# A change to a kernel

A Trainium2 kernel in raw Bass. Each change is traced through the code before it is run; then its result is given, and at the end why.

## The inputs

From the reference program:

~~~python
D_MODEL = 1024
BATCH = 1
SEQ = 512
DEPTH = 1
N_META = 16
HEAD_DIM = 64
SWA_Q_HEADS = D_MODEL // (2 * HEAD_DIM)
SWA_KV_HEADS = max(SWA_Q_HEADS // 4, 1)
SWA_GROUP = SWA_Q_HEADS // SWA_KV_HEADS
FOX_HEADS = D_MODEL // (2 * HEAD_DIM)
SWA_Q_W = SWA_Q_HEADS * HEAD_DIM
SWA_KV_W = SWA_KV_HEADS * HEAD_DIM
FOX_W = FOX_HEADS * HEAD_DIM
D_MIX = SWA_Q_W + FOX_W
OFF_QA = SWA_Q_W
OFF_KA = OFF_QA + SWA_KV_W
OFF_VA = OFF_KA + SWA_KV_W
OFF_QB = OFF_VA + FOX_W
OFF_KB = OFF_QB + FOX_W
OFF_VB = OFF_KB + FOX_W
D_PROJ = OFF_VB + FOX_HEADS
WINDOW = 128
BLOCK = 128
N_BUCKETS = 32
MAX_DISTANCE = 128
D_FF = -(-8 * D_MODEL // (3 * 256)) * 256
EPS = 1e-6
NEG_INF = -1e30
DEPTH_2 = 2
CONF_WIDTH = 512
CONF_KERNEL = 31
SC_WIDTH = 512
SC_KERNEL = 3
MLA_HEADS = 8
QK_NOPE = 64
QK_ROPE = 32
V_HEAD = 64
Q_LORA = 384
KV_LORA = 256
MLA_WIDTH = MLA_HEADS * V_HEAD
ROPE_THETA = 10000.0
Q_BLOCK = 128
N_BRANCH = 3
LN_EPS = 1e-5
RMS_EPS = 1e-6
ADA_SCALE = 0.5
def setup_inputs(seed=0):
    out = dict(first_inputs(seed))
    for name, value in second_inputs(seed + 1).items():
        if name != "x":
            out[name + "_2"] = value
    return out
def setup_inputs(seed=0):
    import zlib
    import numpy as np
    out = dict(_drawn_inputs(seed))
    spreads = {}
    factors = {'sinks': 8.0,
     'b_ada_2': 4.742,
     'conv_a_w_2': 3.335,
     'conv_a_b_2': 8.0,
     'ln_a_g_2': 8.0,
     'ln_a_b_2': 8.0,
     'w_a_out_2': 3.112,
     'q_norm_g_2': 8.0,
     'kv_norm_g_2': 8.0,
     'w_uq_2': 8.0,
     'w_ukv_2': 5.327,
     'w_c_out_2': 5.282}
    for name, (base, spread) in spreads.items():
        noise = np.random.default_rng([zlib.crc32(name.encode()), seed]).standard_normal(out[name].shape)
        drawn = base * np.exp(spread * noise) if base else spread * noise
        out[name] = __import__('jax').numpy.asarray(drawn.astype(out[name].dtype))
    for name, factor in factors.items():
        out[name] = (out[name] * factor).astype(out[name].dtype)
    return out
~~~

## The kernel

This version passes the check below. Parts that the changes do not touch are left out, as marked.

~~~python
import math
from contextlib import ExitStack
import numpy as np
import concourse.bass as bass
from concourse import mybir
ALU = mybir.AluOpType
ACT = mybir.ActivationFunctionType
AX = mybir.AxisListType
F32 = mybir.dt.float32
F32R = mybir.dt.float32r
I32 = mybir.dt.int32
P = 128
T = 512
NM = 16
D = 1024
KD = D // P
DH = 64
HEADS = 8
FF = 2816
KF = FF // P
NB = T // P
# ... lines 22 to 26 left out
MLA_SCALE = (64 + 32) ** -0.5
# ... lines 28 to 33 left out
S_IN, S_OUT, S_GU, S_DOWN = 0, 9, 13, 35
# ... lines 35 to 43 left out
V_LAG, V_LAB = V_CAB + KC, V_CAB + 2 * KC
# ... lines 45 to 51 left out
class Tally:
    def __init__(self, base=0):
        self.base, self.n = base, 0
    def add(self, k=1):
        self.n += k
    def val(self, extra=0):
        return self.base + (self.n + extra)
class Fills:
    def __init__(self, base0=0, base1=0):
        self.f = [Tally(base0), Tally(base1)]
    def take(self, b):
        self.f[b].add()
        return self.f[b].val()
class Chain:
    def __init__(self, eng, sem, base=0):
        self.eng, self.sem, self.base, self.n = eng, sem, base, 0
# ... lines 68 to 71 left out
    def need(self, mark):
        self.eng.wait_ge(self.sem, self.base + mark)
    def link(self, ins):
        self.need(self.mark(ins))
# ... lines 76 to 79 left out
SQ1, SQ2 = 4 * KD, 5 + 2 * KC + EARLY + KD
SPREADS1 = 4
# ... lines 82 to 100 stand in the diff
        t = i // KD
# ... lines 102 to 111 stand in the diff
        base = (nc.sbuf_base + 31) // 32 * 32
        at = [base]
        def sb_at(name, shape, dt, offset):
            assert offset + 4 * int(np.prod(shape[1:])) <= nc.sbuf_usable_end // 32 * 32, name
            return nc.alloc_sbuf_tensor_at(name, shape, dt, offset=offset)
        def sb(name, shape, dt=F32, offset=None):
            if offset is not None:
                at[0] = offset
            t = sb_at(name, shape, dt, at[0])
            at[0] += (4 * int(np.prod(shape[1:])) + 31) // 32 * 32
            return t
        def sem(name):
            return ctx.enter_context(nc.semaphore(name))
# ... lines 125 to 137 left out
        ident = sb("ident", [P, P])
        ones = sb("ones", [P, P])
        mask = sb("mask", [P, NM + 384 + P])
# ... lines 141 to 144 left out
        eps = sb("eps", [P, 2])
# ... lines 146 to 152 left out
        nmax = sb("nmax", [P, 4])
        rsum = sb("rsum", [P, 4])
        rinv = sb("rinv", [P, 4])
        esink = sb("esink", [P, 4])
# ... lines 157 to 159 left out
        warm = sb("warm", [P, 1])
        lnp = sb("lnp", [P, 4, KD])
        delta, var = rsum, rinv
        R0 = at[0]
        o_qb = at[0]
        Qb = sb("Qb", [P, HEADS, T])
# ... lines 166 to 174 stand in the diff
        oh = [t[:, :] for t in fox_h] + [Xh[:, 4 + i, :] for i in range(4)]
        ol = [t[:, :] for t in fox_l] + [Xl[:, 4 + i, :] for i in range(4)]
        o_b0 = at[0]
# ... lines 178 to 186 stand in the diff
        tabb_hi = sb("tabb_hi", [33, HEADS, P], F32R, offset=o_p)
        o_hot = at[0]
        onehot = sb("onehot", [33, ROW])
        onehot_r = sb_at("onehot_r", [33, ROW], F32R, o_hot)
# ... lines 191 to 201 left out
        sinkb = sb("sinkb", [P, 8])
        nsink = sb("nsink", [P, 8])
        tab = sb("tab", [33, 8])
        ntab = sb("ntab", [33, 8])
# ... lines 206 to 211 stand in the diff
        y = sb("y", [P, KD, T])
        act_h = sb("act_h", [P, 4, T], F32R)
# ... lines 214 to 255 left out
        ps = ctx.enter_context(nc.psum_tensor("ps", [P, 8 * T], F32))
        def bank(b, n=T, p0=0, p1=P, c0=0):
            return ps[p0:p1, b * T + c0:b * T + c0 + n]
        def vec(L, c):
            return vec2[:, bass.ds(L, 1), c]
        B_O, B_ST = 6, 7
# ... lines 262 to 272 left out
        tile_full = sem("tile_full")
        slot_done = sem("slot_done")
        bank_read = [sem("bank_read0"), sem("bank_read1")]
# ... lines 276 to 305 left out
        nsink_done = sem("nsink_done")
        va_copied = sem("va_copied")
# ... lines 308 to 313 stand in the diff
        brow_out = sem("brow_out")
        bias_in = sem("bias_in")
        s_full = sem("s_full")
        max_done = sem("max_done")
        exp_done = sem("exp_done")
        p_done = sem("p_done")
        t_full = sem("t_full")
        pt_done = sem("pt_done")
        pv_done = sem("pv_done")
        o_hi = sem("o_hi")
        o_lo = sem("o_lo")
# ... lines 325 to 358 left out
        def _(sp):
# ... lines 360 to 363 left out
            for g in range(N_SLOTS):
                if g >= NBUF:
                    sp.wait_ge(slot_done, g - NBUF + 1)
# ... lines 367 to 370 left out
            sp.wait_ge(out_done, 64)
        @block.gpsimd
# ... lines 373 to 378 stand in the diff
                pool.dma_start(view, a[src]).then_inc(consts_in, 16)
            pool.dma_start(bfb[:, :], a["b_forget"].partition_broadcast(P)).then_inc(consts_in, 16)
            pool.dma_start(sinkb[:, :], a["sinks"].partition_broadcast(P)).then_inc(consts_in, 16)
            pool.dma_start(pos[:, :], a["positions"].partition_broadcast(P)).then_inc(pos_in, 16)
            def add_up(n, norm, tiles):
# ... lines 384 to 387 left out
                pool.wait_ge(s0, c0)
                pool.wait_ge(s1, c1)
                nc.gpsimd.tensor_tensor(acc[:, :], first, second, ALU.add).then_inc(sq_added, 2)
# ... lines 391 to 394 left out
            def squares(k0, n, ready):
                return [(sq[:, (k0 + j) % 2, :], sq_ready, ready + (j + 1)) for j in range(n)]
            for i in range(2):
                heads = slice(HEADS // 2 * i, HEADS // 2 * (i + 1))
                pool.wait_ge(brow_done, heads.stop)
# ... lines 400 to 405 stand in the diff
            skew(bias0[:, :, 0:NM], ROW_W + P - 1 + P, NM)
            skew(bias0[:, :, NM:NM + P], P - 1 + P, P)
            skew(bias1[:, :, 0:NM], ROW_W + P - 1, NM)
            skew(bias1[:, :, NM:NM + 2 * P], P - 1, 2 * P)
            pool.wait_ge(cum_done, 2)
            pool.wait_ge(rows_out, 1)
            pool.dma_start(Kb[64:65, :, :], cum[:, :]).then_inc(aug_in, 16)
            pool.dma_start(Qb[65:66, :, :], ncum[:, NM:NM + T]).then_inc(aug_in, 16)
            pool.wait_ge(slot_done, S_OW + 1)
# ... lines 415 to 446 left out
        def _(pe):
            def wait_fill(fills, b):
                v = fills.f[b].val()
                if not (isinstance(v, int) and v == 0):
                    pe.wait_ge(bank_read[b], v)
                fills.take(b)
            def mm3(o_, whi, wlo, xhi, xlo, start, stop):
                nc.tensor.matmul(o_, whi, xhi, start=start, stop=False)
                nc.tensor.matmul(o_, whi, xlo, start=False, stop=False)
                return nc.tensor.matmul(o_, wlo, xhi, start=False, stop=stop)
# ... lines 457 to 459 left out
            def split_ready(g, part=3):
                pe.wait_ge(w_lo_done, 4 * g + part + 1)
            def w(g, c0, n=P):
                return w_hi[:, g % NBUF, c0:c0 + n], w_lo[:, g % NBUF, c0:c0 + n]
            def pair_tile(g, j, fills, xwait=None, xh=Xh[:, :, :], xl=Xl[:, :, :]):
                wait_fill(fills, j)
                for k in range(KD):
                    if xwait is not None:
                        pe.wait_ge(*xwait(k))
                    whi, wlo = w(g, k * 2 * P + j * P)
# ... lines 470 to 507 left out
            HALF = (NM + T) // 2
# ... lines 509 to 511 left out
            def keys_tile(g, j, first_row):
                wait_fill(fills, j)
                for k in range(KD):
                    if k == 4:
                        bias_row(first_row)
                    whi, wlo = w(g, k * 2 * P + j * P)
# ... lines 518 to 535 left out
            for k in range(KD):
                pe.wait_ge(lo_done, k + 1)
                split_ready(0, k // 2)
                for j in range(2):
                    whi, wlo = w(0, k * 2 * P + j * P)
# ... lines 541 to 569 left out
            pe.wait_ge(brow_done, HEADS)
            for b in range(2):
                pe.wait_ge(bank_read[b], fills.f[b].val())
            pe.wait_ge(v_read, 1)
            wait_fill(fills, 0)
            for g in (3, 4):
                split_ready(g)
                for t in range(NB):
                    for kk in range(4):
                        k = 4 * (g - 3) + kk
                        whi, wlo = w(g, kk * T, T)
# ... lines 581 to 583 left out
                    if g == 4:
                        last.then_inc(tile_full, 1)
                for kk in range(4):
                    k = 4 * (g - 3) + kk
                    whi, wlo = w(g, kk * T, T)
                    last = mm3(bank(0, T, 0, NM), Xh1[:, k, 0:NM], Xl1[:, k, 0:NM], whi, wlo, k == 0, k == KD - 1)
                last.then_inc(slot_done, 1)
                if g == 3:
# ... lines 592 to 595 left out
                    for t in range(NB):
                        last = nc.tensor.matmul(bank(B_ST, T - P * t, 0, 8, c0=P * t), ls[:, t, :],
                                                cum_tri[:, 0:T - P * t], start=False, stop=t == NB - 1)
                    last.then_inc(cum_full, 1)
            split_ready(5)
# ... lines 601 to 677 stand in the diff
            def dense(until):
                nonlocal done
                for i in range(done, until):
                    tile, k, n, g, j = dense_step(i)
                    if k == 0:
                        split_ready(g)
                        wait_fill(fills, tile % 2)
                    if g < S_OF:
                        whi, wlo = w(g, k * 2 * P + j * P)
                        xh, xl = Xh1[:, k, NM:NM + T], Xl1[:, k, NM:NM + T]
                    else:
                        if tile == Q2_TILES + QA_TILES:
                            pe.wait_ge(o_lo, k + 1)
                        whi, wlo = w(g, k * T + j * P)
                        xh, xl = oh[k], ol[k]
                    last = mm3(bank(tile % 2), whi, wlo, xh, xl, k == 0, k == n - 1)
# ... lines 694 to 708 stand in the diff
            for b in range(2):
                pe.wait_ge(bank_read[b], fills.f[b].val())
# ... lines 711 to 737 stand in the diff
                    pe.wait_ge(lo_done, ready + k + 1)
                    if norm is not None and k == KD - 1:
                        token_sums(norm, (norm + 1) * KD, (), B_ST)
                    for i in range(4):
# ... lines 742 to 745 left out
                        whi, wlo = w(g + i // 2, k * 2 * P + i % 2 * P)
                        last = mm3(bank(b0 + i), whi, wlo, Xh[:, k, :], Xl[:, k, :], k == 0, k == KD - 1)
                        if k == KD - 1:
                            last.then_inc(tile_full if i % 2 == 0 else slot_done, 1)
# ... lines 750 to 758 left out
            for g in range(S_GU + 2, S_DOWN):
                split_ready(g)
                for j in range(2):
                    pe.wait_ge(bank_read[j], fills.f[j].val(-1))
                    fills.take(j)
                    for k in range(KD):
                        whi, wlo = w(g, k * 2 * P + j * P)
                        last = mm3(bank(2 * ((g - S_GU) % 2) + j), whi, wlo, Xh[:, k, :], Xl[:, k, :],
                                   k == 0, k == KD - 1)
                    last.then_inc(tile_full if j == 0 else slot_done, 1)
# ... lines 769 to 775 left out
            def down_slot(q):
                g = S_DOWN + q
                split_ready(g)
                def product(kk, j):
                    r = 2 * (q % 2) + kk
                    whi, wlo = w(g, kk * D + j * P)
# ... lines 782 to 808 left out
            for L in range(LAYERS):
                fills = Fills(FILL1[0] + FILL2 * L, FILL1[1] + FILL2 * L)
                G = SLOTS1 + SLOTS2 * L
# ... lines 812 to 818 left out
                for j in range(2):
                    fills.f[j].add(2)
                    for k in range(KD):
                        whi, wlo = w(G + 2, k * 2 * P + j * P)
# ... lines 823 to 829 left out
                for s in range(2):
# ... lines 831 to 834 left out
                    for j in range(4):
                        wait_fill(fills, j % 2)
                        for k in range(3):
                            whi, wlo = w(g, k * 4 * P + j * P)
# ... lines 839 to 913 left out
                for s in range(4):
                    g = G + (L_WO + s)
                    split_ready(g)
                    for j in range(2):
                        wait_fill(fills, j)
                        for k in range(KD):
# ... lines 920 to 923 left out
                            whi, wlo = w(g, k * 2 * P + j * P)
# ... lines 925 to 951 left out
        def _(sc):
            def act_(o_, i_, f, **kw):
                return nc.scalar.activation(o_, i_, f, **kw)
            def slot_hi(g, part=None):
                if g >= N_SLOTS:
                    return
                sc.wait_ge(w_landed[g % NBUF], 16 * (g // NBUF + 1))
                if g >= NBUF:
                    sc.wait_ge(slot_done, g - NBUF + 1)
                c = slice(0, SLOT) if part is None else slice(part * SLOT // 4, (part + 1) * SLOT // 4)
                last = act_(w_hi[:, g % NBUF, c], w_raw[:, g % NBUF, c], ACT.Copy)
                last.then_inc(w_hi_done, 4 if part is None else 1)
# ... lines 964 to 973 left out
            def full(tf, g, last):
                if last:
                    sc.wait_ge(slot_done, g + 1)
                else:
                    tf.add()
                    sc.wait_ge(tile_full, tf.val())
# ... lines 980 to 985 left out
            def bias_row(hd):
                sc.wait_ge(brow_full, hd + 1)
                act_(brow[:, hd, 0:ROW_W], bank(4, ROW_W), ACT.Copy)
                act_(brow[:, hd, ROW_W:ROW], bank(5, ROW_M), ACT.Copy).then_inc(brow_done, 1)
            def token_root(norm, b):
                sc.wait_ge(sum_full, norm + 1)
                act_(rs[:, :], bank(b, NB), ACT.Sqrt, bias=eps[:, 0:1]).then_inc(rt_done, 1)
            sc.wait_ge(init_done, 1)
            act_(warm[:, :], eps[:, 0:1], ACT.Sqrt)
            for j in range(KD):
                sc.wait_ge(x_in[j // 2], 16)
                square(h[:, j, :], j, j)
                if j == 1:
                    sc.wait_ge(meta_in, 32)
                    act_(sqm[:, :, :], metaT[:, :, :], ACT.Square, scale=D ** -0.5).then_inc(meta_sq, 1)
                    act_(wf_hi[:, :, :], wf[:, :, :], ACT.Copy).then_inc(wf_ready, 1)
                if j == 5:
                    sc.wait_ge(meta_full, 1)
                    act_(Rm[:, :], bank(B_O, NM), ACT.Sqrt, bias=eps[:, 0:1]).then_inc(meta_rt, 1)
            slot_hi(0, 0)
            token_root(0, B_ST)
            for part in range(1, 4):
                slot_hi(0, part)
            for j in range(KD):
                hi(Xh1[:, j, :], j, j, Xf1[:, j, :])
# ... lines 1011 to 1018 stand in the diff
            slot_hi(2)
            sc.wait_ge(logits_full, 1)
            act_(cum[:, 0:HALF], bank(B_O, HALF, 0, 8), ACT.Copy)
            act_(cum[:, HALF:2 * HALF], bank(B_ST, HALF, 0, 8), ACT.Copy).then_inc(logits_read, 1)
# ... lines 1023 to 1040 left out
            act_(fa[:, :, :], fa[:, :, :], ACT.Exp, scale=-1.0).then_inc(act_own, 1)
            sc.wait_ge(act_own, 2)
            act_(fa[:, :, :], fa[:, :, :], ACT.Ln, bias=ones[:, 0:1]).then_inc(f_log, 1)
# ... lines 1044 to 1054 left out
            sc.wait_ge(slot_done, 5)
            act_(Vm[0:NM, P:P + T], bank(0, T, 0, NM), ACT.Copy).then_inc(bank_read[0], 1)
            def queries_read(hd0, b):
                for e in range(2):
                    last = act_(Qb[0:DH, hd0 + e, :], bank(b, T, DH * e, DH * (e + 1)), ACT.Copy, scale=-0.125)
                last.then_inc(bank_read[b], 1)
            slot_hi(6)
            sc.wait_ge(rows_out, 1)
# ... lines 1063 to 1094 stand in the diff
            def dense_read(t):
                last = t % 2 == 1 if t < Q2_TILES + QA_TILES else (t - Q2_TILES - QA_TILES) % 4 == 3
                g = S_Q2 + t // 2 if t < Q2_TILES + QA_TILES else S_OF + (t - Q2_TILES - QA_TILES) // 4
# ... lines 1098 to 1100 left out
                elif t < Q2_TILES + QA_TILES:
                    act_(Qa[:, t - Q2_TILES, :], bank(t % 2), ACT.Copy, scale=-0.125).then_inc(bank_read[t % 2], 1)
# ... lines 1103 to 1119 stand in the diff
                for j in range(4):
                    full(tf, s, j == 3)
                    n = 4 * (s - S_OW) + j
# ... lines 1123 to 1137 left out
            act_(R[:, :], bank(B_O), ACT.Copy).then_inc(r_copied, 1)
            sc.wait_ge(c_in, 16)
            act_(cact[:, :], cact[:, :], ACT.Silu).then_inc(cact_done, 1)
            def down_hi(q):
                if q >= 2:
                    sc.wait_ge(slot_done, q + (S_DOWN - 1))
                for kk in range(2):
                    act_(act_h[:, 2 * (q % 2) + kk, :], act[:, 2 * q + kk, :], ACT.Copy).then_inc(ah_done, 1)
# ... lines 1146 to 1174 left out
            for L in range(LAYERS):
                G = SLOTS1 + SLOTS2 * L
# ... lines 1177 to 1214 left out
                for j in range(4):
                    full(tf, G + L_UKV, False)
                    for e in range(2):
                        last = act_(K[0:DH, 2 * j + e, :], bank(j % 2, T, DH * e, DH * (e + 1)), ACT.Copy,
                                    scale=-MLA_SCALE)
# ... lines 1220 to 1323 left out
        def _(ve):
            own = Chain(ve, dve_own)
            def tt(o_, a_, b_, op):
                return nc.vector.tensor_tensor(o_, a_, b_, op)
            def ts(o_, a_, s1, s2, op0, op1=None):
                return nc.vector.tensor_scalar(o_, a_, s1, s2, op0, op1) if op1 is not None else \
                    nc.vector.tensor_scalar(o_, a_, s1, s2, op0)
            def stt(o_, a_, s_, b_, op0, op1):
                return nc.vector.scalar_tensor_tensor(o_, a_, s_, b_, op0, op1)
            def slot_lo(g, part=None):
                if g >= N_SLOTS:
                    return
                ve.wait_ge(w_hi_done, 4 * g + (4 if part is None else part + 1))
                c = slice(0, SLOT) if part is None else slice(part * SLOT // 4, (part + 1) * SLOT // 4)
                last = tt(w_lo[:, g % NBUF, c], w_raw[:, g % NBUF, c], w_hi[:, g % NBUF, c], ALU.subtract)
                last.then_inc(w_lo_done, 4 if part is None else 1)
# ... lines 1340 to 1410 left out
            for hd in range(HEADS):
                t = ts(tabb_hi[:, hd, :], ones[0:33, :], ntab[:, hd:hd + 1], None, ALU.mult)
            own.link(t)
            for hd in range(HEADS):
                last = stt(tabb_lo[:, hd, :], ones[0:33, :], ntab[:, hd:hd + 1], tabb_hi[:, hd, :],
# ... lines 1416 to 1421 stand in the diff
            ts(nsink[:, :], sinkb[:, :], -1.0, None, ALU.mult).then_inc(nsink_done, 1)
            slot_lo(2)
            nc.vector.memset(Kb[64:66, :, :], 1.0)
            slot_lo(3)
# ... lines 1426 to 1429 left out
            tt(fx[0:NM, NB, :], bank(B_O, 8, 0, NM, c0=32 + 8 * NB), bfb[0:NM, :], ALU.add).then_inc(f_biased, 1)
# ... lines 1431 to 1443 left out
            own.link(ts(ang, ang, ropec[:, 2:3], 3.1415925, ALU.add, ALU.min))
            ts(ang, ang, -3.1415925, None, ALU.max).then_inc(ang_done, 1)
            ve.wait_ge(cum_full, 1)
            nc.vector.tensor_copy(cum[:, 0:NM], bank(B_O, NM, 0, 8))
# ... lines 1448 to 1454 stand in the diff
                ve.wait_ge(tile_full, 1 + 3 + t)
                nc.vector.tensor_copy(V[:, t, P:P + T], bank(2 + t)).then_inc(v_read, 1)
            ve.wait_ge(rope_done, 1)
# ... lines 1458 to 1509 stand in the diff
            def raw_rest(j):
                ve.wait_ge(hi_done, KD + j + 1)
# ... lines 1512 to 1612 left out
            for L in range(LAYERS):
                own = Chain(ve, dve_own, OWN1 + OWN2 * L)
                tf = Tally(TF1 + TF2 * L)
                G = SLOTS1 + SLOTS2 * L
# ... lines 1617 to 1893 left out
    def pair(w, a, b):
        slots.append(_slot([_tile(w, a), _tile(w, b)]))
# ... lines 1896 to 1909 left out
    for r0 in (0, 512):
# ... lines 1911 to 1999 left out
~~~

## The check

Each version is built for the chip and then run in the instruction-level simulator with its race detector on. The run must end, and the outputs must be finite and agree with the reference within bounds. A version can fail by a data race, a semaphore race, a deadlock, NaN or inf, wrong values, a read of memory that it has not written, or a refusal by the build. The simulator fills memory that was never written with NaN and refuses most reads of bytes that still belong to an earlier tile. The race detector takes semaphore waits and drains, with what follows from them, as order. Queue order serves between TensorE's matmuls and transposes, except in the row-tile case below; on another engine it does not order a compute instruction's write after an earlier compute instruction's read, whatever the distance. It also counts as data races, when nothing orders them, two engines on one PSUM bank and 32-partition quadrant, reads included; two matmuls from different row tiles of one tiling mode into one bank and quadrant; and two Pool instructions in which different Q7 cores both read or both write the same 16 partitions, the cores being counted from each operand's start partition. A wait on an engine's compute instruction covers its earlier compute instructions. Most reads of SBUF or PSUM bytes last written under another tensor's name are refused, padding included.

## Change 1, to the kernel above

~~~diff
--- before.py
+++ after.py
@@ -82,19 +82,20 @@
 SQUARES2 = 5 + KC + KD
 NORM1, NORM2 = 4, 6
 SP1, SP2 = 2 * KD, KD + 5 + 3 * KC + KD
-OWN1, OWN2 = 166, 196
-UNITS = 2 * HEADS * NB
+OWN1, OWN2 = 134, 196
+BATCHES = 2 * HEADS * 2
+FOX_BATCHES = BATCHES // 2
 S_Q2, S_QA, S_OF, S_OW = 6, 7, 9, 11
 Q2_TILES, QA_TILES, OF_TILES = 2, 4, 8
 DENSE_STEPS = KD * (Q2_TILES + QA_TILES) + 4 * OF_TILES
-FIRST_STEPS = 4
-def dense_until(u):
+FIRST_STEPS = 7
+def dense_until(j):
     q2 = KD * Q2_TILES
-    if u < 0:
+    if j < 0:
         return FIRST_STEPS
-    if u < 12:
-        return FIRST_STEPS + (u + 1) * (q2 - FIRST_STEPS) // 12
-    return q2 + -(-(u - 11) * (DENSE_STEPS - q2) // (UNITS - 12))
+    if j < 6:
+        return FIRST_STEPS + (j + 1) * (q2 - FIRST_STEPS) // 6
+    return q2 + -(-(j - 5) * (DENSE_STEPS - q2) // (BATCHES - 6))
 def dense_step(i):
     n1 = KD * (Q2_TILES + QA_TILES)
     if i < n1:
@@ -102,10 +103,28 @@
         return t, i % KD, KD, S_Q2 + t // 2, t % 2
     t = (i - n1) // 4
     return Q2_TILES + QA_TILES + t, (i - n1) % 4, 4, S_OF + t // 4, t % 4
-def tiles_ended(u):
-    return [dense_step(i)[0] for i in range(dense_until(u - 1), dense_until(u))
+def tiles_ended(j):
+    return [dense_step(i)[0] for i in range(dense_until(j - 1), dense_until(j))
             if dense_step(i)[1] == dense_step(i)[2] - 1]
-SPLITS = {u0 + 2 * k: (g, k) for u0, g in ((1, 7), (9, 8), (18, 9), (31, 10), (44, 11), (55, 12)) for k in range(4)}
+SPLITS = {j0 + k: (g, k) for j0, g in ((0, 7), (4, 8), (9, 9), (15, 10), (22, 11), (27, 12)) for k in range(4)}
+def batch_blocks(j):
+    if j < FOX_BATCHES:
+        return (0, 3) if j % 2 == 0 else (1, 2)
+    return (0, 1) if j % 2 == 0 else (2, 3)
+def batch_keys(j, b):
+    return NM + P * (b + 1 if j < FOX_BATCHES else min(b, 1) + 1)
+def batch_columns(j):
+    first, second = batch_blocks(j)
+    n1, n2 = batch_keys(j, first), batch_keys(j, second)
+    c2 = T - NM if j < FOX_BATCHES and second == 3 else T
+    return ((first, n1, 0, 0), (second, n2, c2, n1))
+def batch_turned(j):
+    first, second = batch_blocks(j)
+    if j >= FOX_BATCHES:
+        return ((0, 0), (1, 0), (1, 1)) if second == 1 else ((2, 1), (2, 2), (3, 2), (3, 3))
+    if second == 3:
+        return ((0, 0), (3, 0), (3, 1), (3, 2), (3, 3))
+    return ((1, 0), (2, 0), (1, 1), (2, 1), (2, 2))
 def program(nc, a, out):
     ctx = ExitStack()
     with ctx:
@@ -166,9 +185,10 @@
         Qa = sb("Qa", [P, 4, T])
         o_kb = at[0]
         Kb = sb("Kb", [P, HEADS, NM + T])
-        Ka = sb("Ka", [P, NM + T])
+        o_ka = at[0]
+        at[0] += 4 * (NM + T)
         V = sb("V", [P, NB, 640])
-        Vm = sb("Vm", [NM, 640])
+        Vm = sb("Vm", [P, 640])
         y1 = sb_at("y1", [P, KD, T], F32, o_qb)
         fox_h = [sb_at(f"fox_h{i}", [P, T], F32R, o_kb + 8 * (NM + T) * i) for i in range(4)]
         fox_l = [sb_at(f"fox_l{i}", [P, T], F32R, o_kb + 8 * (NM + T) * i + 4 * T) for i in range(4)]
@@ -178,9 +198,9 @@
         bias0 = sb("bias0", [P, HEADS, NM + P])
         bias1 = sb("bias1", [P, HEADS, NM + 2 * P])
         o_p = at[0]
-        Pr = sb("Pr", [P, 3, NM + T])
-        PT = sb("PT", [P, NB, T])
-        PTm = sb("PTm", [NM, T])
+        Pr = sb("Pr", [P, 2, 2 * NM + 5 * P])
+        PT = sb("PT", [P, 2, 5 * P])
+        PTm = sb("PTm", [P, 2, 2 * P], offset=o_p + 15040)
         o_end = at[0]
         brow = sb_at("brow", [P, HEADS, ROW], F32, o_qb)
         assert 4 * HEADS * ROW <= 4 * (HEADS + 4) * T
@@ -206,6 +226,7 @@
         fx = sb("fx", [P, NB + 1, 8])
         fa = sb("fa", [P, NB + 1, 8])
         ls = sb("ls", [P, NB + 1, 8])
+        Ka = [sb_at("Ka0", [P, NM + T], F32, o_ka), sb("Ka1", [P, NM + T])]
         cum = sb("cum", [8, NM + T], offset=o_p + 10816)
         ncum = sb("ncum", [8, NM + T], offset=o_p + 10816 + 2112)
         act = sb("act", [P, KF, T], offset=R0)
@@ -308,6 +329,9 @@
         va_turned = sem("va_turned")
         v_read = sem("v_read")
         rows_out = sem("rows_out")
+        pads_zero = sem("pads_zero")
+        rows_zero = sem("rows_zero")
+        sink_done = sem("sink_done")
         tabb_done = sem("tabb_done")
         brow_full = sem("brow_full")
         brow_done = sem("brow_done")
@@ -373,6 +397,8 @@
         def _(pool):
             pool.dma_start(ident[:, :], a["ident"]).then_inc(first_in, 16)
             pool.dma_start(vec1[:, :], a["vec1"]).then_inc(first_in, 16)
+            for pad in (Vm[:, :], PTm[:, :, :], Ka[0][DH:P, :], Ka[1][0:DH, :], Kb[DH:P, :, :]):
+                nc.gpsimd.memset(pad, 0.0).then_inc(pads_zero, 1)
             pool.wait_ge(x_in[3], 16)
             for dst, src in ((mask, "mask"), (vec2, "vec2"), (ropec, "ropec"), (cum_tri, "cum_tri")):
                 view = dst[:, :, :] if len(dst.shape) == 3 else dst[:, :]
@@ -400,6 +426,7 @@
                 pool.dma_start(scratch[heads, 0:P * ROW].rearrange("h (p r) -> p h r", r=ROW), brow[:, heads, :]
                                ).then_inc(brow_out, 16)
             pool.wait_ge(brow_out, 32)
+            nc.gpsimd.memset(Qb[DH:P, :, :], 0.0).then_inc(rows_zero, 1)
             def skew(dst, c0, n):
                 src = scratch[:, c0:c0 + P * (ROW - 1)].rearrange("h (p r) -> p h r", r=ROW - 1)[:, :, 0:n]
                 pool.dma_start(dst, src).then_inc(bias_in, 16)
@@ -601,77 +628,74 @@
             for j in range(2):
                 pair_tile(5, j, fills, None, Xh1[:, :, NM:NM + T], Xl1[:, :, NM:NM + T]
                           ).then_inc(tile_full if j == 0 else slot_done, 1)
-            def score_banks(u):
-                return 2 + 2 * (u % 2)
-            def fox_scores(u):
-                hd, b = u // NB, u % NB
-                c = score_banks(u)
-                q = Qb[0:66, hd, b * P:(b + 1) * P]
-                if b < 3:
-                    n = NM + P * (b + 1)
-                    return nc.tensor.matmul(bank(c + 1, n), q, Kb[0:66, hd, 0:n], start=True, stop=True)
-                nc.tensor.matmul(bank(c, NM, c0=T - NM), q, Kb[0:66, hd, 0:NM], start=True, stop=True)
-                return nc.tensor.matmul(bank(c + 1), q, Kb[0:66, hd, NM:NM + T], start=True, stop=True)
-            def swa_head(u):
-                i = (u - UNITS // 2) // NB
-                return i // 2, i % 2
-            def swa_scores(u):
-                i, kv = swa_head(u)
-                b = u % NB
-                c = score_banks(u)
-                r = slice(kv * DH, (kv + 1) * DH)
-                q = Qa[r, i, b * P:(b + 1) * P]
-                if b < 2:
-                    n = NM + P * (b + 1)
-                    return nc.tensor.matmul(bank(c + 1, n), q, Ka[r, 0:n], start=True, stop=True)
-                nc.tensor.matmul(bank(c + 1, NM), q, Ka[r, 0:NM], start=True, stop=True)
-                return nc.tensor.matmul(bank(c + 1, 2 * P, c0=NM), q, Ka[r, NM + P * (b - 1):NM + P * (b + 1)],
-                                        start=True, stop=True)
-            def scores(u):
-                if u >= 2:
-                    pe.wait_ge(pt_done, u - 1)
-                if u == UNITS // 4:
+            def buffer(j, c0, n, p1=P):
+                return ps[0:p1, 2 * T * (1 + j % 2) + c0:2 * T * (1 + j % 2) + c0 + n]
+            def fox_scores(j):
+                hd = j // 2
+                for b, n, c0, _ in batch_columns(j):
+                    q = Qb[:, hd, b * P:(b + 1) * P]
+                    if b == 3:
+                        nc.tensor.matmul(buffer(j, c0, NM), q, Kb[:, hd, 0:NM], start=True, stop=True)
+                        last = nc.tensor.matmul(buffer(j, T, T), q, Kb[:, hd, NM:NM + T], start=True, stop=True)
+                    else:
+                        last = nc.tensor.matmul(buffer(j, c0, n), q, Kb[:, hd, 0:n], start=True, stop=True)
+                return last
+            def swa_scores(j):
+                i, kv = (j - FOX_BATCHES) // 4, (j - FOX_BATCHES) // 2 % 2
+                for b, n, c0, _ in batch_columns(j):
+                    q = Qa[:, i, b * P:(b + 1) * P]
+                    if b < 2:
+                        last = nc.tensor.matmul(buffer(j, c0, n), q, Ka[kv][:, 0:n], start=True, stop=True)
+                    else:
+                        nc.tensor.matmul(buffer(j, c0, NM), q, Ka[kv][:, 0:NM], start=True, stop=True)
+                        last = nc.tensor.matmul(buffer(j, c0 + NM, 2 * P), q,
+                                                Ka[kv][:, NM + P * (b - 1):NM + P * (b + 1)], start=True, stop=True)
+                return last
+            def scores(j):
+                if j >= 2:
+                    pe.wait_ge(pt_done, j - 1)
+                if j == FOX_BATCHES // 2:
                     for b in range(2):
                         pe.wait_ge(bank_read[b], q2_fills[b])
-                if u >= UNITS // 2 and u % (2 * NB) == 0:
-                    i = (u - UNITS // 2) // (2 * NB)
+                if j >= FOX_BATCHES and j % 4 == 0:
+                    i = (j - FOX_BATCHES) // 4
                     pe.wait_ge(bank_read[i % 2], qa_fills[i])
-                (fox_scores if u < UNITS // 2 else swa_scores)(u).then_inc(s_full, 1)
-            def transposes(u):
-                b = u % NB
-                c = score_banks(u)
-                n = b + 1 if u < UNITS // 2 else min(b, 1) + 1
-                pe.wait_ge(p_done, u + 1)
-                nc.tensor.transpose(bank(c, P, 0, NM), Pr[:, u % 3, 0:NM], ident[:, :])
-                for k in range(n):
-                    last = nc.tensor.transpose(bank(c + 1, P, c0=P * k), Pr[:, u % 3, NM + P * k:NM + P * (k + 1)],
-                                               ident[:, :])
+                (fox_scores if j < FOX_BATCHES else swa_scores)(j).then_inc(s_full, 1)
+            def transposes(j):
+                pe.wait_ge(p_done, j + 1)
+                units = batch_columns(j)
+                for i, (_, _, _, r0) in enumerate(units):
+                    nc.tensor.transpose(buffer(j, P * i, P, NM), Pr[:, j % 2, r0:r0 + NM], ident[:, :])
+                r0_of = {b: r0 for b, _, _, r0 in units}
+                for m_, (b, k) in enumerate(batch_turned(j)):
+                    kk = k if j < FOX_BATCHES else k - max(b - 1, 0)
+                    c = r0_of[b] + NM + P * kk
+                    last = nc.tensor.transpose(buffer(j, 2 * P + P * m_, P), Pr[:, j % 2, c:c + P], ident[:, :])
                 last.then_inc(t_full, 1)
-            def out_block(hd, b):
+            def values(j):
+                hd = j // 2
+                if hd >= 4 and hd % 2 == 0 and j % 2 == 0:
+                    pe.wait_ge(o_lo, hd // 2 - 1)
+                pe.wait_ge(pt_done, j + 1)
                 e = hd % 2
-                return bank(B_O + hd // 2 % 2, P, DH * e, DH * (e + 1), c0=P * b)
-            def fox_pv(hd, b):
-                cols = slice(P + DH * hd, P + DH * (hd + 1))
-                o_ = out_block(hd, b)
-                q = slice(P * b, P * (b + 1))
-                nc.tensor.matmul(o_, Vm[0:NM, cols], PTm[0:NM, q], start=True, stop=False)
-                for k in range(b + 1):
-                    last = nc.tensor.matmul(o_, V[:, k, cols], PT[:, k, q], start=False, stop=k == b)
-                return last
-            def swa_pv(hd, b):
-                cols = slice(DH * (hd % 2), DH * (hd % 2 + 1))
-                o_ = out_block(hd, b)
-                q = slice(P * b, P * (b + 1))
-                nc.tensor.matmul(o_, Vm[0:NM, cols], PTm[0:NM, q], start=True, stop=False)
-                if b:
-                    nc.tensor.matmul(o_, V[:, b - 1, cols], PT[:, 0, q], start=False, stop=False)
-                return nc.tensor.matmul(o_, V[:, b, cols], PT[:, min(b, 1), q], start=False, stop=True)
-            def values(u):
-                hd, b = u // NB, u % NB
-                if hd >= 4 and hd % 2 == 0 and b == 0:
-                    pe.wait_ge(o_lo, hd // 2 - 1)
-                pe.wait_ge(pt_done, u + 1)
-                (fox_pv if hd < HEADS else swa_pv)(hd, b).then_inc(pv_done, 1)
+                cols = slice(P + DH * hd, P + DH * (hd + 1)) if hd < HEADS else slice(DH * e, DH * (e + 1))
+                head = bank(B_O + hd // 2 % 2, T, DH * e, DH * (e + 1)).rearrange("p (b q) -> p b q", b=NB)
+                first, second = batch_blocks(j)
+                both = head[:, first:second + 1:second - first, :]
+                def pair(x):
+                    return x.rearrange("p (b q) -> p b q", b=2)
+                nc.tensor.matmul(both, Vm[:, cols], pair(PTm[:, j % 2, :]), start=True, stop=False)
+                turned = batch_turned(j)
+                m_ = 0
+                while m_ < len(turned):
+                    b, k = turned[m_]
+                    n = 2 if m_ + 1 < len(turned) and turned[m_ + 1][1] == k else 1
+                    moving = PT[:, j % 2, P * m_:P * (m_ + n)]
+                    m_ += n
+                    last = nc.tensor.matmul(both if n == 2 else head[:, b, :], V[:, k, cols],
+                                            pair(moving) if n == 2 else moving,
+                                            start=False, stop=m_ == len(turned))
+                last.then_inc(pv_done, 1)
             q2_fills = [fills.f[b].val(1) for b in range(2)]
             qa_fills = [fills.f[i % 2].val(2 + i // 2) for i in range(QA_TILES)]
             done = 0
@@ -694,15 +718,16 @@
                     if k == n - 1:
                         last.then_inc(slot_done if j == (1 if g < S_OF else 3) else tile_full, 1)
                 done = until
-            def window_step(k):
+            def window_step(k, tiles):
                 pe.wait_ge(o_lo, 4 + k + 1)
-                for j in range(2):
-                    if k == 0:
+                for j in tiles:
+                    if k == 0 and j < 2:
                         wait_fill(fills, j)
                     whi, wlo = w(S_OW, k * T + j * P)
                     last = mm3(bank(j), whi, wlo, oh[4 + k], ol[4 + k], k == 0, k == 3)
                     if k == 3:
-                        last.then_inc(tile_full, 1)
+                        last.then_inc(slot_done if j == 3 else tile_full, 1)
+            pe.wait_ge(pads_zero, 5)
             pe.wait_ge(cum_done, 2)
             pe.wait_ge(aug_in, 32)
             pe.wait_ge(v_read, 1 + NB)
@@ -711,27 +736,31 @@
             scores(0)
             scores(1)
             dense(dense_until(-1))
-            for u in range(UNITS):
-                transposes(u)
-                dense(dense_until(u))
-                if u + 2 < UNITS:
-                    scores(u + 2)
-                if u == UNITS - 1:
+            for j in range(BATCHES):
+                transposes(j)
+                dense(dense_until(j))
+                if j + 2 < BATCHES:
+                    scores(j + 2)
+                if j == BATCHES - 1:
                     split_ready(S_OW)
-                    window_step(0)
-                    window_step(1)
-                values(u)
+                    window_step(0, (0, 1))
+                    window_step(1, (0, 1))
+                values(j)
             assert done == DENSE_STEPS
-            window_step(2)
-            window_step(3)
-            for g in range(S_OW, S_GU):
-                split_ready(g)
-                for j in range(2 if g == S_OW else 0, 4):
-                    wait_fill(fills, j % 2)
-                    for k in range(4):
-                        whi, wlo = w(g, k * T + j * P)
-                        last = mm3(bank(j % 2), whi, wlo, oh[4 + k], ol[4 + k], k == 0, k == 3)
-                    last.then_inc(slot_done if j == 3 else tile_full, 1)
+            window_step(2, (0, 1))
+            for k in range(3):
+                window_step(k, (2, 3))
+            window_step(3, range(4))
+            for j in range(2):
+                fills.f[j].add(1)
+            split_ready(S_OW + 1)
+            for j in range(4):
+                pe.wait_ge(bank_read[j % 2], fills.f[j % 2].val(-1))
+                fills.take(j % 2)
+                for k in range(4):
+                    whi, wlo = w(S_OW + 1, k * T + j * P)
+                    last = mm3(bank(j), whi, wlo, oh[4 + k], ol[4 + k], k == 0, k == 3)
+                last.then_inc(slot_done if j == 3 else tile_full, 1)
             def two_slots(g, ready, b0, norm=None):
                 split_ready(g)
                 for k in range(KD):
@@ -1011,8 +1040,12 @@
             slot_hi(1)
             HALF = (NM + T) // 2
             full(tf, 0, False)
-            act_(Ka[:, 0:HALF], bank(0, HALF), ACT.Copy)
-            act_(Ka[:, HALF:2 * HALF], bank(1, HALF), ACT.Copy).then_inc(bank_read[0], 1)
+            sc.wait_ge(pads_zero, 5)
+            for kv in range(2):
+                r = slice(DH * kv, DH * (kv + 1))
+                act_(Ka[kv][r, 0:HALF], bank(0, HALF, DH * kv, DH * (kv + 1)), ACT.Copy)
+                last = act_(Ka[kv][r, HALF:2 * HALF], bank(1, HALF, DH * kv, DH * (kv + 1)), ACT.Copy)
+            last.then_inc(bank_read[0], 1)
             full(tf, 0, True)
             act_(va[:, 0:HALF], bank(2, HALF), ACT.Copy).then_inc(bank_read[1], 1)
             act_(va[:, HALF:2 * HALF], bank(3, HALF), ACT.Copy).then_inc(va_copied, 1)
@@ -1063,32 +1096,30 @@
             for j in range(2):
                 full(tf, 5, j == 1)
                 queries_read(2 * j, j)
-            def exp_unit(u):
-                b, k = u % NB, u % 4
-                swa = u >= UNITS // 2
-                n = NM + P * ((min(b, 1) if swa else b) + 1)
-                c0 = (3 + 2 * (u % 2)) * T - (NM if not swa and b == 3 else 0)
-                sc.wait_ge(max_done, u + 1)
-                if u >= 3:
-                    sc.wait_ge(t_full, u - 2)
-                act_(Pr[:, u % 3, 0:n], ps[:, c0:c0 + n], ACT.Exp, scale=-1.0, bias=nmax[:, k:k + 1],
-                     accum_out=rsum[:, k:k + 1]).then_inc(exp_done, 1)
-                if swa:
-                    i = (u - UNITS // 2) // NB
+            def exps(j):
+                k0 = 2 * (j % 2)
+                base = 2 * T * (1 + j % 2)
+                sc.wait_ge(max_done, j + 1)
+                if j >= 2:
+                    sc.wait_ge(t_full, j - 1)
+                if j >= FOX_BATCHES:
+                    i = (j - FOX_BATCHES) // 2
                     hs = i // 2 + 4 * (i % 2)
-                    act_(esink[:, k:k + 1], nmax[:, k:k + 1], ACT.Exp, bias=sinkb[:, hs:hs + 1]).then_inc(exp_done, 1)
-            def pt_unit(u):
-                b = u % NB
-                c = 2 + 2 * (u % 2)
-                n = b + 1 if u < UNITS // 2 else min(b, 1) + 1
-                sc.wait_ge(t_full, u + 1)
-                if u >= NB:
-                    sc.wait_ge(pv_done, u - NB + 1)
-                act_(PT[:, 0:n, b * P:(b + 1) * P],
-                     bank(c + 1, P * n).rearrange("p (k q) -> p k q", k=n), ACT.Copy)
-                act_(PTm[0:NM, b * P:(b + 1) * P], bank(c, P, 0, NM), ACT.Copy).then_inc(pt_done, 1)
+                    act_(esink[:, k0:k0 + 2], nmax[:, k0:k0 + 2], ACT.Exp, bias=sinkb[:, hs:hs + 1]
+                         ).then_inc(sink_done, 1)
+                for i, (_, n, c0, r0) in enumerate(batch_columns(j)):
+                    act_(Pr[:, j % 2, r0:r0 + n], ps[:, base + c0:base + c0 + n], ACT.Exp, scale=-1.0,
+                         bias=nmax[:, k0 + i:k0 + i + 1], accum_out=rsum[:, k0 + i:k0 + i + 1]).then_inc(exp_done, 1)
+            def turned_copy(j):
+                c = 2 * T * (1 + j % 2)
+                n = P * len(batch_turned(j))
+                sc.wait_ge(t_full, j + 1)
+                if j >= 2:
+                    sc.wait_ge(pv_done, j - 1)
+                act_(PT[:, j % 2, 0:n], ps[:, c + 2 * P:c + 2 * P + n], ACT.Copy)
+                act_(PTm[0:NM, j % 2, :], ps[0:NM, c:c + 2 * P], ACT.Copy).then_inc(pt_done, 1)
             def out_hi(i):
-                sc.wait_ge(pv_done, 2 * NB * (i + 1))
+                sc.wait_ge(pv_done, 4 * (i + 1))
                 if i == 4:
                     sc.wait_ge(slot_done, S_OF)
                 act_(oh[i], bank(B_O + i % 2), ACT.Copy).then_inc(o_hi, 1)
@@ -1103,17 +1134,18 @@
                 else:
                     act_(y1[:, t - Q2_TILES - QA_TILES, :], bank(t % 2), ACT.Copy).then_inc(bank_read[t % 2], 1)
             sc.wait_ge(aug_in, 32)
-            exp_unit(0)
-            for u in range(UNITS):
-                if u + 1 < UNITS:
-                    exp_unit(u + 1)
-                pt_unit(u)
-                for t in tiles_ended(u):
+            act_(warm[:, :], eps[:, 0:1], ACT.Exp)
+            exps(0)
+            for j in range(BATCHES):
+                if j + 1 < BATCHES:
+                    exps(j + 1)
+                turned_copy(j)
+                for t in tiles_ended(j):
                     dense_read(t)
-                if u in SPLITS:
-                    slot_hi(*SPLITS[u])
-                if u % (2 * NB) == 1 and u > 1:
-                    out_hi(u // (2 * NB) - 1)
+                if j in SPLITS:
+                    slot_hi(*SPLITS[j])
+                if j % 4 == 0 and j:
+                    out_hi(j // 4 - 1)
             out_hi(7)
             act_(warm[:, :], eps[:, 0:1], ACT.Sqrt)
             for s in range(S_OW, S_GU):
@@ -1416,6 +1448,7 @@
                            ALU.mult, ALU.subtract)
             last.then_inc(tabb_done, 1)
             ve.wait_ge(va_turned, 1)
+            ve.wait_ge(pads_zero, 5)
             nc.vector.tensor_copy(V[:, :, 0:P], bank(4).rearrange("p (k q) -> p k q", k=NB))
             nc.vector.tensor_copy(Vm[0:NM, 0:P], bank(5, P, 0, NM)).then_inc(v_read, 1)
             ve.wait_ge(consts_in, 16 * N_CONST)
@@ -1448,7 +1481,7 @@
             own.link(nc.vector.tensor_copy(cum[:, NM:NM + T], bank(B_ST, T, 0, 8)))
             ts(ncum[:, 0:NM], cum[:, 0:NM], -1.0, None, ALU.mult).then_inc(cum_done, 1)
             ts(ncum[:, NM:NM + T], cum[:, NM:NM + T], -1.0, None, ALU.mult).then_inc(cum_done, 1)
-            ve.wait_ge(brow_out, 32)
+            ve.wait_ge(rows_zero, 1)
             nc.vector.memset(Qb[64:66, :, :], 1.0).then_inc(rows_out, 1)
             for t in range(NB):
                 tf.add()
@@ -1458,52 +1491,59 @@
             own.link(ts(rope_q[:, :], rope_q[:, :], ropec[:, 3:4], None, ALU.mult))
             nc.vector.memset(rope_q[0:DH, :], 1.0).then_inc(ada_done, 1)
             slot_lo(6)
-            def max_unit(u):
-                b, k = u % NB, u % 4
-                if u < UNITS // 2:
-                    n, first = NM + P * (b + 1), 3e38
-                    add = mask[:, 384 - P * b:384 - P * b + n]
-                else:
-                    i = (u - UNITS // 2) // NB
-                    hs = i // 2 + 4 * (i % 2)
-                    n = NM + P * (min(b, 1) + 1)
-                    add = (bias1 if b else bias0)[:, hs, :]
-                    first = nsink[:, hs:hs + 1]
-                c0 = (3 + 2 * (u % 2)) * T - (NM if u < UNITS // 2 and b == 3 else 0)
-                ve.wait_ge(s_full, u + 1)
-                nc.vector.tensor_tensor_reduce(ps[:, c0:c0 + n], ps[:, c0:c0 + n], add, 1.0, first, ALU.add, ALU.min,
-                                               nmax[:, k:k + 1]).then_inc(max_done, 1)
-            def norm_unit(u):
-                b, k = u % NB, u % 4
-                swa = u >= UNITS // 2
-                n = NM + P * ((min(b, 1) if swa else b) + 1)
-                ve.wait_ge(exp_done, UNITS // 2 + 2 * (u + 1 - UNITS // 2) if swa else u + 1)
-                if swa:
-                    own.link(tt(rsum[:, k:k + 1], rsum[:, k:k + 1], esink[:, k:k + 1], ALU.add))
-                own.link(nc.vector.reciprocal(rinv[:, k:k + 1], rsum[:, k:k + 1]))
-                ts(Pr[:, u % 3, 0:n], Pr[:, u % 3, 0:n], rinv[:, k:k + 1], None, ALU.mult).then_inc(p_done, 1)
+            def maxima(j):
+                k0 = 2 * (j % 2)
+                base = 2 * T * (1 + j % 2)
+                ve.wait_ge(s_full, j + 1)
+                for i, (b, n, c0, _) in enumerate(batch_columns(j)):
+                    if j < FOX_BATCHES:
+                        add, first = mask[:, 384 - P * b:384 - P * b + n], 3e38
+                    else:
+                        hd = (j - FOX_BATCHES) // 2
+                        hs = hd // 2 + 4 * (hd % 2)
+                        add, first = (bias1 if b else bias0)[:, hs, :], nsink[:, hs:hs + 1]
+                    s = ps[:, base + c0:base + c0 + n]
+                    last = nc.vector.tensor_tensor_reduce(s, s, add, 1.0, first, ALU.add, ALU.min,
+                                                          nmax[:, k0 + i:k0 + i + 1])
+                last.then_inc(max_done, 1)
+            def normed(j):
+                k0 = 2 * (j % 2)
+                k = slice(k0, k0 + 2)
+                if j >= FOX_BATCHES:
+                    ve.wait_ge(exp_done, 2 * j + 2)
+                    ve.wait_ge(sink_done, j - FOX_BATCHES + 1)
+                    own.link(tt(rsum[:, k], rsum[:, k], esink[:, k], ALU.add))
+                    own.link(nc.vector.reciprocal(rinv[:, k], rsum[:, k]))
+                for i, (_, n, _, r0) in enumerate(batch_columns(j)):
+                    c = slice(k0 + i, k0 + i + 1)
+                    if j < FOX_BATCHES:
+                        ve.wait_ge(exp_done, 2 * j + i + 1)
+                        own.link(nc.vector.reciprocal(rinv[:, c], rsum[:, c]))
+                    p = Pr[:, j % 2, r0:r0 + n]
+                    last = ts(p, p, rinv[:, c], None, ALU.mult)
+                last.then_inc(p_done, 1)
             def out_lo(i):
                 ve.wait_ge(o_hi, i + 1)
                 tt(ol[i], bank(B_O + i % 2), oh[i], ALU.subtract).then_inc(o_lo, 1)
-            max_unit(0)
-            for u in range(UNITS):
-                norm_unit(u)
-                if u + 1 == UNITS // 2:
+            maxima(0)
+            for j in range(BATCHES):
+                normed(j)
+                if j + 1 == FOX_BATCHES:
                     ve.wait_ge(bias_in, 64)
                     ve.wait_ge(nsink_done, 1)
-                if u + 1 < UNITS:
-                    max_unit(u + 1)
-                if u in SPLITS:
-                    slot_lo(*SPLITS[u])
-                if u % (2 * NB) == 3 and u > 3:
-                    out_lo(u // (2 * NB) - 1)
+                if j + 1 < BATCHES:
+                    maxima(j + 1)
+                if j in SPLITS:
+                    slot_lo(*SPLITS[j])
+                if j % 4 == 1 and j > 4:
+                    out_lo(j // 4 - 1)
             out_lo(7)
             tf.n = TF1 - (KD - 1) - KF - (S_GU - S_OW) * 3
             for s in range(S_OW, S_GU):
                 for j in range(4):
                     full(tf, s, j == 3)
                     n = 4 * (s - S_OW) + j
-                    tt(y1[:, n, :], bank(j % 2), y1[:, n, :], ALU.add).then_inc(bank_read[j % 2], 1)
+                    tt(y1[:, n, :], bank(j), y1[:, n, :], ALU.add).then_inc(bank_read[j % 2], 1)
                     if n == 2:
                         slot_lo(S_GU)
             slot_lo(S_GU + 1)
~~~

### Trace

1. Hunks in order.
- Constants: `OWN1` 166→134, `BATCHES`=32, new dense pacing, `SPLITS` and batch helpers.
- SBUF: `Ka` becomes `Ka0` (at `o_ka`) and `Ka1`; `Vm` gets 128 partitions; `Pr` [P,2,672], `PT` [P,2,640], `PTm` [P,2,256] at `o_p + 15040`.
- Semaphores `pads_zero`, `rows_zero`, `sink_done`.
- Pool: five pad memsets at the start; memset of `Qb[DH:P]` after `brow_out`.
- PE: scores and transposes per batch in banks 2-3 or 4-5, values in bank 6 or 7, contraction over 128 rows; window tiles in banks 0-3.
- ACT: `Ka` split copies, `exps`, `turned_copy`, one extra `warm` Exp.
- DVE: waits on `pads_zero`, `rows_zero`; `maxima`, `normed`; the `y1` add reads `bank(j)`.

2. Counts. `own.link` before: 32 fox × 1 + 32 swa × 2 = 96. After: 16 × 2 + 16 × 2 = 64. The difference 32 equals 166 − 134. `dense_until(5)` = 7 + 6·9//6 = 16; `dense_until(31)` = 16 + 26·64/26 = 80 = `DENSE_STEPS`. `exp_done` rises 2 per batch, `pv_done` 1 per batch, 4 batches per head pair, matching `4 * (i + 1)`.

3. Space. `Pr` is 5376 bytes, `PT` 5120, ending at `o_p`+10496; `cum`/`ncum` fill 10816 to 15040; `PTm` takes 15040 to 17088. The old `o_end` was 6336+8192+2048 = 16576, so growth is 512. `Ka1` follows `ls` in a chain whose earlier part is left out; its address cannot be formed.

4. Are the pads under the right names? `Kb[DH:P]` is zeroed first, then `memset(Kb[64:66], 1.0)` on DVE follows `ve.wait_ge(pads_zero, 5)`. `Qb` aliases `brow`; its memset follows `pool.wait_ge(brow_out, 32)`, and DVE's `Qb[64:66]` memset waits `rows_zero`. ACT's `Qb[0:DH]` writes follow `rows_out`, which now follows `brow_out` through Pool. `fox_h`/`fox_l` overwrite `Kb` only from `out_hi(i)` on, j = 4(i+1): fox_h0 and fox_l0 lie in heads 0-1, whose scores (batches 0-3) precede `pv_done` 4. The Pool memsets: `Vm` and `PTm` both start at partition 0, so the same core writes the same partitions. `Ka[0][DH:P]` starts at partition 64, so counted from its start core 0 writes partitions 64-79, while in `memset(Vm[:, :])` and `memset(PTm)` core 4 wrote partitions 64-79. No wait stands between the five memsets: each only does `.then_inc(pads_zero, 1)`. The check's rule names two Pool instructions in which different Q7 cores both write the same 16 partitions, cores counted from each operand's start partition, without asking for the same bytes. The Trainium skill, "GPSIMD Engine Reference", states that consecutive Pool instructions are no barrier between cores. So `PTm` (core 4 on 64-79) followed by `Ka[0][DH:P]` (core 0 on 64-79) fits the rule. `Ka[1][0:DH]` touches 0-63 with cores 0-3, as `Vm` does, and is clean; `Kb[DH:P]` repeats the conflict with `PTm` and `Vm`. This comes at the third Pool compute instruction, on every schedule.

5. The later `Qb[DH:P]` memset: the preceding Pool wait is `brow_done`, from ACT's `bias_row`, which comes after ACT's `sc.wait_ge(pads_zero, 5)` if its calls lie after the first `full(tf, 0, False)`; those calls are left out. `add_up` calls near it are also not printed.

6. The extra `warm` write. `act_(warm, ..., ACT.Exp)` is a write after the first `warm` Sqrt on ACT. The later `sc.wait_ge(act_own, 2)` waits on a later ACT instruction, which covers the first write. The closing `warm` Sqrt follows waits on `pv_done`, which descend from `pt_done`. Ordered.

7. PSUM layout. Fox j=0: block 0 at columns 0-144; block 3 meta at 496-512 (first bank), keys 512-1024. j=1: 272 columns at 0, 400 at 512. Swa j=17: meta at c0, window at c0+16..c0+272. No matmul crosses a bank. Transposes: meta at 0-256, turned blocks from 256 to at most 896, each 128 wide and aligned. `Pr` use: 144+528 = 272+400 = 672, the row size.

8. Bank conflicts in a batch. `maxima(j)` follows `s_full`; `exps(j)` follows `max_done` j+1 on the last reduce; `normed` touches only SBUF; `transposes(j)` waits `p_done` j+1, behind `exp_done` 2j+2; `turned_copy(j)` waits `t_full`; `scores(j+2)` waits `pt_done` j+1. The chain is closed.

9. Small tiles. `nmax[k0]` at j+2 is rewritten after `s_full` j+3, behind `pt_done` j+1, which covers `exps(j)`. `rsum`, `esink` rewritten in `exps(j+2)` after `t_full` j+1, behind `p_done` j+1. `rinv` rewritten after `exp_done` of j+2, which descends from the same `p_done`. `PT` reuse waits `pv_done` j−1.

10. Values. `start=True` writes both blocks in bank 6/7, partitions 64e upward; j odd clears the bits but the even batch has finished accumulating. j=0: `both` = blocks 0,3 (step 3); pair (0,0),(3,0), then singles. j=17: (2,1) single, pair (2,2),(3,2), single (3,3); kk = 0,1,0,1. Rows 16-127 of `Vm` and `PTm` are zero. `Qa` over 128 rows meets zeros in the other half of `Ka[kv]`. The arithmetic agrees.

11. Deadlock test on `SPLITS`. Slot 7 is split at j=0..3 and first needed at step 16, j=6. Slot 9 at j=9..12, needed at step 48: `dense_until(18)` = 16+32 = 48, so j=19. That tile waits `o_lo` k+1 ≤ 4; step 51 has k=3 and `dense_until(19)` = 16+35 = 51, so j=20; `out_lo(3)` runs at j=17. `values(8)` waits `o_lo` 1, given at j=5. `scores(16)` is issued at j=14 after `dense_until(14)` = 39, tile 2 ended at step 23. `NBUF` is not printed, so the `slot_done` waits in `slot_hi` cannot be run.

12. Window tail. Banks 2-3 are written after `values(31)`'s `pt_done` 32 wait, past batch 30's copy. For slot 12, j=0 `val(-1)` is the fill count of slot 11's tile 0, j=2 that of tile 2, read from bank 2. The `bank_read` increments all come from DVE in order here. The ACT side of these tiles is left out.

13. Weighing. Counts, PSUM chains and indices close. The one fault the printed lines show is step 4: unwaited Pool memsets with start partitions 0 and 64 place different counted cores on partitions 64-127. It is met at the very start and on every schedule. The doubt is whether the rule applies to disjoint tensors; as worded it does. The forecast is a data race.

Verdict before the run: it fails with a data race (chance of passing: 30 in 100).

### Result

The version failed with a data race.

~~~text
RaceCondition: Serialization hazard (Pool instruction with Q7 core 4 writing SBUF partitions 64-79 then Pool instruction with Q7 core 0 writing SBUF partitions 64-79): the earlier instruction is Pool instruction #8 and engine Pool is only synchronized with Pool instructions through #4 when the current instruction issues; two Q7 cores both reading, or both writing, the same 16 SBUF partitions at the same time can corrupt data and hang the Pool engine (seen on trn2 hardware). Make the Pool engine wait for the earlier instruction's completion before it issues the current one.
Earlier instruction:
I-444 :  PL Memset out=[dt.float32@PTm_100_set:[[512, 128], [1, 512]]] mode=Const constant=0  update:S[pads_zero]++1
Current instruction:
I-445 :  PL Memset out=[dt.float32@Ka0_122_set+33792:[[528, 64], [1, 528]]] mode=Const constant=0  update:S[pads_zero]++1
~~~

## Trying a fix

Step 4 found this fault: I-444, the `PTm` memset (#8), has core 4 on partitions 64-79 and I-445, `Ka0`, has core 0 there. A wait on `pads_zero` after each memset orders them, and also separates the same-shaped `Kb` memset from what Pool runs next.

~~~diff
--- before.py
+++ after.py
@@ -398,6 +398,7 @@
             pool.dma_start(ident[:, :], a["ident"]).then_inc(first_in, 16)
             pool.dma_start(vec1[:, :], a["vec1"]).then_inc(first_in, 16)
-            for pad in (Vm[:, :], PTm[:, :, :], Ka[0][DH:P, :], Ka[1][0:DH, :], Kb[DH:P, :, :]):
+            for i, pad in enumerate((Vm[:, :], PTm[:, :, :], Ka[0][DH:P, :], Ka[1][0:DH, :], Kb[DH:P, :, :])):
                 nc.gpsimd.memset(pad, 0.0).then_inc(pads_zero, 1)
+                pool.wait_ge(pads_zero, i + 1)
             pool.wait_ge(x_in[3], 16)
             for dst, src in ((mask, "mask"), (vec2, "vec2"), (ropec, "ropec"), (cum_tri, "cum_tri")):
~~~

Each memset completes before Pool issues the next instruction, and the fifth wait covers the full-height `tensor_tensor` in `add_up`. Only these five instructions raise `pads_zero`, so counts 1 to 5 are reachable, the other engines' waits for 5 still hold, and no cycle arises. The `Qb[DH:P]` memset likely stands behind `brow_done`. What remains is a second fault in left-out lines, such as an address shared with a pad zeroed so early; that keeps the odds moderate. Chance of passing: 75 in 100.

The patched version passed the check.

The pass confirms that ordering the memsets clears the report and that no second fault shows; it settles nothing about a chip. The patch cures the fault, with more order than needed: of the first four waits, only the second parts cores that differ on shared partitions. The forecast's "same-shaped" is loose: the `Kb` memset covers the partitions of the `Ka[0]` one, 64 to 127, but is eight times as long on each. The forecast's "covers the full-height `tensor_tensor` in `add_up`" guesses at `acc`'s height and the calls' place.

## Why change 1 failed

The deciding rule comes from the check's statement and the message: two Pool instructions in which different Q7 cores write the same 16 partitions need a wait or an explicit drain between them, whatever bytes they touch. Before the change these five memsets did not exist.

The message reports corruption and hangs seen on trn2, so on a chip the pair could corrupt data or hang the Pool engine; this version was not run on one.

The trace in hindsight. Step 4 decided it and named the reported pair. Its remark that `Ka[1][0:DH]` "is clean" holds too: its cores 0-3 on partitions 0-63 are the ones that `Vm` and `PTm` have there, and `Ka[0][DH:P]` touches only 64-127. Step 5 misnames one wait: the Pool wait directly before the `Qb[DH:P, :, :]` memset is `pool.wait_ge(brow_out, 32)`, with `brow_done` waited on earlier; the verdict did not rest on it. Step 13's doubt is settled: the rule applies to disjoint tensors. Steps 3, 11 and 12 stopped at left-out lines; the patched version alters only the memset loop, so those places raise nothing in the simulator.

To carry over. When a change adds consecutive Pool instructions whose operands start at different partitions, count the Q7 cores from each start partition. Where two different cores both read or both write the same 16 partitions, even in different tensors, look for a wait or an explicit drain that orders Pool after the earlier instruction.
